# A change to a kernel

A Trainium2 kernel in Tile. Each change is traced through the code before it is run; then its result is given, and at the end why.

## The inputs

From the reference program:

~~~python
D_MODEL = 1024
BATCH = 1
SEQ = 1024
DEPTH = 1
DEC_BATCH = 8
DEC_SEQ = 1
PAST_LEN = 8192
PAGE_SIZE = 128
A_HEADS = 4
A_DK = 128
A_DV = 128
A_KWIDTH = A_HEADS * A_DK
A_WIDTH = A_HEADS * A_DV
CONV_WIDTH = 4
CONV_CH = 2 * A_KWIDTH + A_WIDTH
DELTA_CHUNK = 64
B_GROUPS = 4
B_WIDTH = D_MODEL // 2
B_CHUNK = 128
MEM_LEN = 256
C_HEADS = 4
C_DH = 128
C_WIDTH = C_HEADS * C_DH
N_BRANCH = 3
EPS = 1e-6
SPLIT_SIZES = (A_KWIDTH, A_KWIDTH, A_WIDTH, A_HEADS, A_HEADS, A_WIDTH,
               B_WIDTH, B_WIDTH, B_WIDTH, C_WIDTH, C_WIDTH, N_BRANCH * D_MODEL)
IN_COLS = sum(SPLIT_SIZES)
kernel_name = "hybrid_delta_chunkmlp_memxattn_step"
_first_inputs = setup_inputs
_narrow_inputs = setup_inputs
~~~

The reference program's inputs, by name, type and shape:

~~~text
x_prompt: float32 [1, 1024, 1024]
x_sample: float32 [8, 1, 1024]
cache_mem_k: float32 [1, 8, 256, 4, 128]
cache_mem_v: float32 [1, 8, 256, 4, 128]
state_delta: float32 [1, 8, 4, 128, 128]
state_conv: float32 [1, 8, 3, 1536]
mem_prompt: float32 [1, 256, 1024]
norm_g: float32 [1, 1024]
w_in: float32 [1, 1024, 7688]
conv_w: float32 [1, 4, 1536]
a_log: float32 [1, 4]
dt_bias: float32 [1, 4]
a_norm_g: float32 [1, 128]
ln_v_g: float32 [1, 512]
ln_v_b: float32 [1, 512]
w_spatial: float32 [1, 4, 128, 128]
b_spatial: float32 [1, 4, 128]
mem_norm_g: float32 [1, 1024]
w_mem_kv: float32 [1, 1024, 1024]
w_br_a: float32 [1, 512, 1024]
w_br_b: float32 [1, 512, 1024]
w_br_c: float32 [1, 512, 1024]
b_gate: float32 [1, 3, 1024]
w_out: float32 [1, 1024, 1024]
final_norm_g: float32 [1024]
~~~

## The kernel

This version passes the check below. Parts that the changes do not touch are left out, as marked.

~~~python
from contextlib import ExitStack
import numpy as np
import concourse.bass as bass
import concourse.bacc as bacc
import concourse.tile as tile
from concourse import mybir
from concourse._compat import with_exitstack
from concourse.bass_utils import run_bass_kernel_spmd
from concourse.masks import make_identity
F32 = mybir.dt.float32
F32R = mybir.dt.float32r
I32 = mybir.dt.int32
AF = mybir.ActivationFunctionType
ALU = mybir.AluOpType
AX = mybir.AxisListType
PSUM = bass.MemoryType.PSUM
DRAM = bass.MemoryType.DRAM
P = 128
D = 1024
T = 1024
NB = 8
NT = T + NB
KT = D // P
NTP = 1088
NS = 3
COLS = [slice(0, 320), slice(320, 640), slice(640, NT)]
H = 4
CC = 8
MEM = 256
EPS = 1e-6
DKS = 128 ** -0.5
NEG = -1.0e30
PARTS = [slice(0, 256), slice(256, 512), slice(512, 768), slice(768, NT)]
O_Q, O_K, O_V, O_AB, O_AG = 0, 512, 1024, 1536, 1544
O_BU, O_BV, O_BG, O_CQ, O_CG, O_MG = 2056, 2568, 3080, 3592, 4104, 4616
_INS = [
# ... lines 37 to 60 left out
_OUTS = [
# ... lines 62 to 73 left out
    def by_part(v):
        return v.reshape(-1, P).T
# ... lines 76 to 80 left out
    def tiles(w):
        return w.reshape(-1, P, w.shape[1] // P, P).transpose(2, 1, 0, 3).reshape(w.shape[1] // P, P, -1)
# ... lines 83 to 108 left out
    def __init__(self):
        self.items = []
    def add(self, gen):
        self.items.append([gen, 0])
    def tick(self):
        for it in list(self.items):
            if it[1] > 0:
                it[1] -= 1
                continue
            try:
                it[1] = next(it[0]) or 0
            except StopIteration:
                self.items.remove(it)
    def until(self, cond):
        while not cond():
            assert self.items
            self.tick()
@with_exitstack
def tile_mixer_step(ctx: ExitStack, tc: tile.TileContext, a):
    nc = tc.nc
    V, S, G, PE, SP = nc.vector, nc.scalar, nc.gpsimd, nc.tensor, nc.sync
    ctx.enter_context(tc.manual_schedule())
    run = Streams()
    tick = run.tick
    done = set()
    def pool(name, bufs=1, **kw):
        return tc.tile_pool(name=name, bufs=bufs, **kw)
    def scoped(st, name, bufs=1, side="left"):
        return st.enter_context(pool(name, bufs, side=side, reuse_waits="tile"))
# ... lines 138 to 144 left out
    def pj():
        return ps.tile([P, 512], F32, tag="pj", name="pj", bufs=2)
    def tp():
        return ps.tile([P, 512], F32, tag="tp", name="tp", bufs=2)
    def dl():
        return ps.tile([P, 512], F32, tag="dl", name="dl", bufs=4)
    def f32(ap):
        return ap.bitcast(F32)
    def split(hi, lo, src):
        S.copy(out=hi, in_=src)
        V.tensor_tensor(out=lo, in0=src, in1=f32(hi), op=ALU.subtract)
    def rsqrt_ops(out, x, tag):
        t = sm.tile([P, x.shape[1]], F32, tag=tag + "_t", name="rs_t")[: x.shape[0]]
        yield V.tensor_scalar(
            out=out.bitcast(I32), in0=x.bitcast(I32), scalar1=-0.5,
            scalar2=float(0x5F3759DF), op0=ALU.mult, op1=ALU.add,
        )
        for _ in range(3):
            yield V.tensor_tensor(out=t, in0=out, in1=out, op=ALU.mult)
            yield V.scalar_tensor_tensor(out=t, in0=t, scalar=0.5, in1=x, op0=ALU.mult, op1=ALU.mult)
            yield V.scalar_tensor_tensor(
                out=out, in0=t, scalar=1.5, in1=out, op0=ALU.subtract, op1=ALU.mult, reverse0=True
            )
    def rsqrt(out, x, tag):
        for _ in rsqrt_ops(out, x, tag):
            pass
    def rsqrt_slow(out, x, tag, per=4):
        for i, _ in enumerate(rsqrt_ops(out, x, tag)):
            if i % per == per - 1:
                yield
    ident = const.tile([P, P], F32, name="ident")
    make_identity(nc, ident)
    ones = const.tile([P, P], F32, name="ones")
    G.memset(ones, 1.0)
    colv = const.tile([P, 89], F32, name="colv")
    const.tile([P, 184], F32, name="pad")
    c_mn, c_bg, c_cw, c_an = 8, 16, 40, 88
    hTh = big.tile([P, KT, NTP], F32R, name="hTh")
    hTl = big.tile([P, KT, NTP], F32R, name="hTl")
    def transpose(out, in_):
        p = in_.shape[0]
        PE.transpose(out, in_, ident[:p, :p])
    gate_col = [(br, f) for br in (0, 2, 1) for f in range(KT)]
    n_gate = [1]
    def gates(n):
        n_gate[0] += n
        return [("gate", i) for i in range(n_gate[0] - n, n_gate[0])]
# ... lines 192 to 203 left out
    plan_c += gates(1)
    plan_m = [("gate", 0)] + [("br", i) for i in range(3 * KT)]
    assert n_gate[0] == 3 * KT
    tile0 = dict(q=0, k=4, v=8, ag=12, bu=16, bv=20, bg=24, cq=28, cg=32, kv=60)
    def w_of(kind, i):
        if kind == "br":
            br, f = gate_col[i]
            return a["w_br"][br, f], H
        if kind == "gate":
            br, f = gate_col[i]
            return a["w_tiles"][36 + br * KT + f], KT
        return a["w_tiles"][tile0[kind] + i], KT
    order = [(k, i) + w_of(k, i) for k, i in sum(plan_a, []) + plan_c + plan_m]
    raws, splits, w_pos = {}, {}, [0]
    def w_load(i, eng=None):
        if i < len(order) and i not in raws:
            nk = order[i][3]
            raws[i] = wp.tile([P, KT, P], F32, tag="raw", name="raw", bufs=4)[:, :nk]
            (eng or S).dma_start(out=raws[i].rearrange("p k n -> p (k n)"), in_=order[i][2])
    def w_split(i, slow=True, eng=V, pool=wp, first=False):
        if i < len(order) and i not in splits:
            nk = order[i][3]
            hi = pool.tile([P, KT, P], F32R, tag="whi", name="whi")[:, :nk]
            lo = pool.tile([P, KT, P], F32R, tag="wlo", name="wlo")[:, :nk]
            splits[i] = (hi, lo)
            if first:
                V.tensor_scalar(out=hi, in0=raws[i], scalar1=1.0, scalar2=None, op0=ALU.mult)
            else:
                S.copy(out=hi, in_=raws[i])
            if slow:
                yield
            eng.tensor_tensor(out=lo, in0=raws[i], in1=f32(hi), op=ALU.subtract)
    def w_next(*key, now=False):
        i = w_pos[0]
        w_pos[0] += 1
        assert order[i][:2] == key
        w_load(i + 2)
        w_load(i + 3)
        for _ in w_split(i, slow=False):
            pass
        def ahead():
            if not now:
                yield
            yield from w_split(i + 1)
        run.add(ahead())
        return splits.pop(i)
    def mm3(out, wh, wl, rh, rl, nk, ticks=True):
        ops = [(w(k), r(k)) for w, r in ((wh, rh), (wh, rl), (wl, rh)) for k in range(nk)]
        for i, (w, r) in enumerate(ops):
            PE.matmul(out, lhsT=w, rhs=r, start=(i == 0), stop=(i == len(ops) - 1))
            if ticks and i % 6 == 5:
                tick()
    def h_group(w, n, sl=None):
        sl = sl or COLS[n]
        o = pj()[:, :sl.stop - sl.start]
        mm3(o, lambda k: w[0][:, k], lambda k: w[1][:, k], lambda k: hTh[:, k, sl], lambda k: hTl[:, k, sl], KT)
        return sl, o
    def project(kind, i, evac):
        w = w_next(kind, i)
        for n in range(NS):
            evac(n, *h_group(w, n))
    def spread(np_, rs, tiles):
        t = dl()
        at = 0
        for i, n in tiles:
            dg = np_.tile([P, P], F32, tag="dg", name="dg", bufs=2)[:n, :n]
            V.tensor_scalar(out=dg, in0=ident[:n, :n], scalar1=rs[:n, i:i + 1], scalar2=None, op0=ALU.mult)
            PE.matmul(t[:, at:at + n], lhsT=ones[:n], rhs=dg, start=True, stop=True)
            at += n
        return t[:, :at]
    def scale(x, r, col, k):
        V.scalar_tensor_tensor(
            out=x[:, k], in0=x[:, k], scalar=colv[:, col + k:col + k + 1], in1=r, op0=ALU.mult, op1=ALU.mult
        )
    def mem_norm(np_, srcs, dst_h, dst_l):
        ss = np_.tile([P, 2], F32, tag="nss", name="mss")
        r = np_.tile([P, 2], F32, tag="nrs", name="mrs")
        xt = np_.tile([P, KT, MEM], F32, name="memT", bufs=1)
        xs = []
        for i, src in enumerate(srcs):
            x = np_.tile([P, D], F32, tag="x", name="x")
            SP.dma_start(out=x, in_=src)
            xs.append(x)
        SP.dma_start(out=xt, in_=a["mem_t"])
        yield 6
# ... lines 289 to 291 left out
        V.tensor_scalar(out=ss, in0=ss, scalar1=1.0 / D, scalar2=EPS, op0=ALU.mult, op1=ALU.add)
        yield from rsqrt_slow(r, ss, "m", 2)
        t = spread(np_, r, [(0, P), (1, P)])
        yield 1
# ... lines 296 to 305 left out
    warm = const.tile([P, 1], F32, name="warm")
# ... lines 307 to 310 left out
    rows = [P] * CC + [NB]
    part = PARTS
    in_part = [(0, 1), (2, 3), (4, 5), (6, 7, 8)]
    xT = [np_.tile([P, KT, s.stop - s.start], F32, name=f"xT{n}") for n, s in enumerate(part)]
    xin = {}
    def x_load(*tiles):
        for i in tiles:
            x = xin[i] = np_.tile([P, D], F32, tag="x", name="x", bufs=5)
            SP.dma_start(out=x[:rows[i]], in_=srcs[i])
    def xt_load(n):
        SP.dma_start(
            out=xT[n].rearrange("p k n -> p (k n)"), in_=a["x_t"][:, KT * part[n].start:KT * part[n].stop]
        )
    SP.dma_start(out=colv, in_=a["cols"])
    xt_load(0)
    x_load(0, 1)
    w_load(1, SP)
    xt_load(1)
    w_load(2, SP)
    x_load(2, 3)
    xt_load(2)
    x_load(4)
    xt_load(3)
    nss = np_.tile([P, 9], F32, name="nss")
    nrs = np_.tile([P, 9], F32, name="nrs")
    V.memset(nss, 1.0)
    rbc = np_.tile([P, NT], F32, name="rbc")
    xst = ExitStack()
    xp = scoped(xst, "xp")
    scT = xp.tile([P, 12, 24], F32, name="scT")
    wab = xp.tile([P, KT, 8], F32, name="wab")
    wab2 = xp.tile([P, KT, 16], F32R, name="wab2")
    def n_square(*tiles):
        for i in tiles:
            x = xin[i][:rows[i]]
            S.activation(out=x, in_=x, func=AF.Square, accum_out=nss[:rows[i], i:i + 1])
    def n_newton(n):
        sl = slice(in_part[n][0], in_part[n][-1] + 1)
        x = nss[:, sl]
        V.tensor_scalar(out=x, in0=x, scalar1=1.0 / D, scalar2=EPS, op0=ALU.mult, op1=ALU.add)
        for _ in rsqrt_ops(nrs[:, sl], x, f"n{n}"):
            pass
        for i in in_part[n]:
            dg = np_.tile([P, P], F32, tag="dg", name="dg", bufs=3)[:rows[i], :rows[i]]
            V.tensor_scalar(
                out=dg, in0=ident[:rows[i], :rows[i]], scalar1=nrs[:rows[i], i:i + 1], scalar2=None, op0=ALU.mult
            )
            dgs[i] = dg
    def n_spread(n):
        t = tp()[:, :part[n].stop - part[n].start]
        at = 0
        for i in in_part[n]:
            PE.matmul(t[:, at:at + rows[i]], lhsT=ones[:rows[i]], rhs=dgs[i], start=True, stop=True)
            at += rows[i]
        S.copy(out=rbc[:, part[n]], in_=t)
    def hi_raw(n):
        for k in range(KT):
            S.mul(out=hTh[:, k, part[n]], in_=xT[n][:, k], mul=colv[:, k:k + 1])
    def lo_raw(n):
        for k in range(KT):
            V.scalar_tensor_tensor(
                out=hTl[:, k, part[n]], in0=xT[n][:, k], scalar=colv[:, k:k + 1], in1=f32(hTh[:, k, part[n]]),
                op0=ALU.mult, op1=ALU.subtract,
            )
    def n_scale(n):
        for k in range(KT):
            scale(xT[n], rbc[:, part[n]], 0, k)
    def n_again(n):
        for b in range(2):
            ks = slice(b * 4, b * 4 + 4)
            split(hTh[:, ks, part[n]], hTl[:, ks, part[n]], xT[n][:, ks])
    dgs = {}
    t = tp()
    for i in range(20):
        PE.matmul(t[:, :P], lhsT=ident, rhs=ones, start=True, stop=True)
    ya_d, bv_d, ug_d, yc_d, yb_d = (
        [dr.tile([P, NT], F32, name=f"{n}{h}") for h in range(H)] for n in ("ya", "bv", "ug", "yc", "yb")
    )
    gate_d = {}
    def stage():
        return wp.tile([P, NT], F32, tag="stg", name="stg", bufs=3)
    def bc4(x):
        return x.unsqueeze(2).to_broadcast([P, x.shape[1], P])
# ... lines 394 to 396 left out
    def conv_gen(ti, dstk, raw, key):
        SP.dma_start(out=a["conv_new"][ti * P:(ti + 1) * P], in_=raw[:, T:T + 3 + NB])
        cw = [colv[:, c_cw + j * 12 + ti:c_cw + j * 12 + ti + 1] for j in range(4)]
        d = dstk[:, :T]
        s = scT[:, ti].rearrange("p (b j) -> p j b", j=3)
        e = dstk[:, T:NT]
        while key == ("q", 0) and "ab" not in done:
            yield
        V.tensor_scalar(out=d, in0=raw[:, 0:T], scalar1=cw[0], scalar2=None, op0=ALU.mult)
        V.tensor_scalar(out=e, in0=s[:, 0], scalar1=cw[0], scalar2=None, op0=ALU.mult)
        yield
        for j in range(1, 4):
            V.scalar_tensor_tensor(out=d, in0=raw[:, j:j + T], scalar=cw[j], in1=d, op0=ALU.mult, op1=ALU.add)
            x = s[:, j] if j < 3 else raw[:, 3 + T:3 + NT]
            V.scalar_tensor_tensor(out=e, in0=x, scalar=cw[j], in1=e, op0=ALU.mult, op1=ALU.add)
            yield 1
# ... lines 413 to 415 left out
    def qkv_tile(name, h):
        if name == "k":
            kq_t[h] = xp.tile([P, 2, NT], F32, tag="kq", name="kq")
            v_t[h] = xp.tile([P, NT], F32, tag="vt", name="vt")
# ... lines 420 to 424 left out
        raw = xp.tile([P, 3 + NT], F32, tag="xraw", name="xraw", bufs=2)
        S.mul(out=raw[:, 0:3], in_=ones[:, 0:3], mul=0.0)
        def evac(n, sl, o, scaled=True):
            if scaled:
                S.copy(out=raw[:, 3 + sl.start:3 + sl.stop], in_=o)
            else:
                V.tensor_tensor(out=raw[:, 3 + sl.start:3 + sl.stop], in0=o, in1=rbc[:, sl], op=ALU.mult)
            if n == NS - 1:
                run.add(conv_gen(ti, dstk, raw, (name, h)))
        return evac
    bv0 = stage()
    evacs = [
        qkv_tile("k", 0), qkv_tile("v", 0),
        lambda n, sl, o, scaled: V.tensor_tensor(out=bv0[:, sl], in0=o, in1=rbc[:, sl], op=ALU.mult),
    ]
    held = {}
    def raw_group(n, i, w):
        o = (pj if n % 2 == 0 and i < 2 else dl)()[:, :part[n].stop - part[n].start]
        sl = part[n]
        mm3(o, lambda k: w[0][:, k], lambda k: w[1][:, k], lambda k: hTh[:, k, sl], lambda k: hTl[:, k, sl], KT)
        held[n, i] = o
    def raw_evac(n, tiles=(0, 1, 2)):
        for i in tiles:
            evacs[i](NS - 1 if n == 3 else 0, part[n], held.pop((n, i)), False)
    w_pos[0] = 5
    wsp = [w_split(0, first=True), w_split(1), w_split(2, pool=np_)]
    next(wsp[0])
    hi_raw(0)
    next(wsp[1])
    lo_raw(0)
    next(wsp[0], None)
    next(wsp[1], None)
    next(wsp[2])
    next(wsp[2], None)
    w3 = [splits.pop(i) for i in range(3)]
    raw_group(0, 0, w3[0])
# ... lines 461 to 488 left out
    SP.dma_start(out=wab, in_=a["w_ab"])
    SP.dma_start(out=scT, in_=a["conv_old"])
    SP.dma_start(out=a["conv_kept"], in_=a["state_conv"][:, 1:3, :])
# ... lines 492 to 498 left out
    raw_group(3, 0, w3[0])
    for _ in w_split(3, slow=False):
        pass
    raw_group(3, 1, w3[1])
# ... lines 503 to 508 left out
    SP.dma_start(out=bv_d[0], in_=bv0)
    e_q = None
    w4 = w_split(4)
    next(w4)
    for n in range(4):
        raw_group(n, 0, splits[3])
        if n == 0:
            run.until(lambda: ("k", 0) in done)
            e_q = qkv_tile("q", 0)
        e_q(NS - 1 if n == 3 else 0, part[n], held.pop((n, 0)), False)
        if n == 0:
            next(w4, None)
        if n == 0:
            n_scale(2)
# ... lines 523 to 525 left out
    for n in range(4):
        raw_group(n, 0, w)
        V.tensor_tensor(out=bv1[:, part[n]], in0=held.pop((n, 0)), in1=rbc[:, part[n]], op=ALU.mult)
        if n == 0:
            split(wab2[:, :, 0:8], wab2[:, :, 8:16], wab)
        if n == 1:
            n_scale(3)
        n_again(n)
    for _ in w_split(5, slow=False):
        pass
    SP.dma_start(out=bv_d[1], in_=bv1)
    nst.close()
    dp = scoped(dst, "dp")
    mask = dp.tile([P, P], F32, name="mask")
# ... lines 540 to 543 left out
    ut = dp.tile([P, P], F32, name="ut")
# ... lines 545 to 547 left out
    al_bc = dp.tile([P, 2, H], F32, name="al_bc")
    SP.dma_start(out=al_bc[:, 0], in_=a["a_log"].partition_broadcast(P))
    SP.dma_start(out=al_bc[:, 1], in_=a["dt_bias"].partition_broadcast(P))
    U = dp.tile([P, CC, P], F32, name="U")
    G.memset(U, 0.0)
    TA = dp.tile([64, CC, 64], F32, name="TA")
    G.memset(TA, 0.0)
    ab = dp.tile([16, 9 * P], F32, tag="r", name="ab")
    G.memset(ab[:, NT:], 0.0)
    beta = dp.tile([P, H, 9], F32, name="beta")
    g = dp.tile([P, H, 9], F32, name="g")
    gc = dp.tile([P, H, CC], F32, name="gc")
    egl = dp.tile([P, H, CC], F32, name="egl")
    ekd = dp.tile([P, H, CC], F32, name="ekd")
    gcd = dr.tile([32, P], F32, name="gcd")
    bs = dp.tile([P, H, NB], F32, name="bs")
    as_ = dp.tile([P, H, NB], F32, name="as_")
    for n in range(NS):
        sl = COLS[n]
# ... lines 567 to 574 left out
    def gates_gen():
# ... lines 576 to 579 left out
        ab2 = dp.tile([P, 9, 2, 8], F32, name="ab2")
        V.tensor_copy(out=ab2, in_=t[:, :144].rearrange("p (i s n) -> p i s n", i=9, s=2))
        abt = dp.tile([P, 2, H, 9], F32, name="abt")
# ... lines 583 to 588 left out
        V.tensor_tensor(out=z, in0=z, in1=al_bc[:, 1].unsqueeze(2).to_broadcast([P, H, 9]), op=ALU.add)
        e1 = dp.tile([P, H, 9], F32, name="e1")
        V.tensor_scalar(out=e1, in0=z, scalar1=-1.0, scalar2=None, op0=ALU.mult)
        V.tensor_tensor(out=e1, in0=z, in1=e1, op=ALU.min)
# ... lines 593 to 597 left out
        V.tensor_scalar(out=beta, in0=beta, scalar1=1.0, scalar2=None, op0=ALU.add)
        V.reciprocal(out=beta, in_=beta)
        s1 = dp.tile([P, H, 9], F32, name="s1")
        V.tensor_scalar(out=s1, in0=e1, scalar1=2.0, scalar2=None, op0=ALU.add)
        V.reciprocal(out=s1, in_=s1)
        V.tensor_tensor(out=s1, in0=s1, in1=e1, op=ALU.mult)
        s2 = dp.tile([P, H, 9], F32, name="s2")
        V.tensor_tensor(out=s2, in0=s1, in1=s1, op=ALU.mult)
        V.tensor_scalar(out=e1, in0=s2, scalar1=2.0 / 17.0, scalar2=None, op0=ALU.mult)
# ... lines 607 to 611 left out
        V.scalar_tensor_tensor(out=e1, in0=e1, scalar=2.0, in1=s1, op0=ALU.add, op1=ALU.mult)
        V.scalar_tensor_tensor(out=z, in0=z, scalar=0.0, in1=e1, op0=ALU.max, op1=ALU.add)
# ... lines 614 to 616 left out
        gp = dp.tile([P, H, CC], F32, name="gp")
        V.tensor_copy(out=gp, in_=g[:, :, :CC])
# ... lines 619 to 624 left out
        gcr = dp.tile([32, P], F32, name="gcr")
        S.copy(out=gcr, in_=t[:32, 128:256])
        SP.dma_start(out=gcd, in_=gcr)
        sbg = dr.tile([NB, 2, H], F32, name="sbg")
        SP.dma_start(out=sbg[:, 0], in_=beta[:NB, :, 8])
        SP.dma_start(out=sbg[:, 1], in_=g[:NB, :, 8])
        tg = t[:, 32:64].rearrange("p (h c) -> p h c", h=H)
        V.tensor_copy(out=gc, in_=t[:, 0:32].rearrange("p (h c) -> p h c", h=H))
        V.tensor_tensor(out=ekd, in0=tg, in1=gc, op=ALU.subtract)
        S.activation(out=egl, in_=tg, func=AF.Exp)
        S.activation(out=ekd, in_=ekd, func=AF.Exp)
        sbb = dp.tile([P, NB, 2, H], F32, name="sbb")
        SP.dma_start(out=sbb, in_=sbg.rearrange("b t h -> (b t h)").partition_broadcast(P))
        done.add("gates")
        yield 12
        V.tensor_copy(out=bs, in_=sbb[:, :, 0].rearrange("p b h -> p h b"))
# ... lines 641 to 643 left out
    kqp = dp.tile([P, NB, 32], F32, name="kqp")
    G.memset(kqp, 0.0)
    def sample_gen(h):
# ... lines 647 to 651 left out
        pr = sm.tile([P, 3, NB], F32, tag="pr", name="pr")
        V.tensor_tensor(out=pr[:, 0], in0=ks, in1=ks, op=ALU.mult)
        V.tensor_tensor(out=pr[:, 1], in0=qs, in1=qs, op=ALU.mult)
        V.tensor_tensor(out=pr[:, 2], in0=ks, in1=qs, op=ALU.mult)
# ... lines 656 to 658 left out
        ssn = sm.tile([P, 24], F32, tag="ssn", name="ssn")
        V.tensor_scalar(out=ssn, in0=t[:, 0:24], scalar1=EPS, scalar2=None, op0=ALU.add)
        kqd = sm.tile([P, NB], F32, tag="kqd", name="kqd")
        V.tensor_copy(out=kqd, in_=t[:, 16:24])
        yield
        rn = sm.tile([P, 16], F32, tag="rn", name="rn")
        yield from rsqrt_slow(rn, ssn[:, 0:16], "ds")
        V.tensor_scalar(out=rn[:, 8:16], in0=rn[:, 8:16], scalar1=DKS, scalar2=None, op0=ALU.mult)
        kqn = kqp[:, :, 0:2].rearrange("p b t -> p t b")
        V.tensor_tensor(out=kqn, in0=kq, in1=rn.rearrange("p (t b) -> p t b", t=2), op=ALU.mult)
        V.tensor_tensor(out=kqd, in0=kqd, in1=rn[:, 0:8], op=ALU.mult)
        V.tensor_tensor(out=kqd, in0=kqd, in1=rn[:, 8:16], op=ALU.mult)
# ... lines 671 to 680 left out
        rr = dp.tile([P, 2, P], F32, tag="rr", name="rr")
# ... lines 682 to 688 left out
        d = sm.tile([P, NB], F32, tag="dd", name="dd")
# ... lines 690 to 692 left out
        o = sm.tile([P, NB], F32, tag="do", name="do")
# ... lines 694 to 696 left out
        V.tensor_tensor(out=d, in0=vs, in1=d, op=ALU.subtract)
        V.tensor_tensor(out=d, in0=d, in1=bs[:, h], op=ALU.mult)
        yield
        V.tensor_tensor(out=kqd, in0=kqd, in1=d, op=ALU.mult)
        V.tensor_tensor(out=o, in0=o, in1=kqd, op=ALU.add)
        o2 = sm.tile([P, NB], F32, tag="do2", name="do2")
        V.tensor_tensor(out=o2, in0=o, in1=o, op=ALU.mult)
# ... lines 704 to 707 left out
        drow = dp.tile([NB, P], F32, tag="drow", name="drow", bufs=2)
        S.copy(out=drow, in_=t[:NB, P:2 * P])
        V.tensor_scalar(out=o2, in0=t[:, 0:8], scalar1=1.0 / P, scalar2=EPS, op0=ALU.mult, op1=ALU.add)
        dd = dr.tile([NB, P], F32, tag="ddr", name="ddr", bufs=4)
        SP.dma_start(out=dd, in_=drow)
        dbc = dp.tile([P, NB, P], F32, tag="dbc", name="dbc")
        SP.dma_start(out=dbc, in_=dd.rearrange("b v -> (b v)").partition_broadcast(P))
        ro = sm.tile([P, NB], F32, tag="dro", name="dro")
        yield
        yield from rsqrt_slow(ro, o2, "do")
        V.tensor_tensor(out=o, in0=o, in1=ro, op=ALU.mult)
        yield
        V.tensor_tensor(out=st, in0=st, in1=bc4(as_[:, h]), op=ALU.mult)
# ... lines 721 to 727 left out
        SP.dma_start(out=a["sd_sample"][:, h].rearrange("b k v -> k b v"), in_=st)
# ... lines 729 to 735 left out
    def junk():
        return dp.tile([P, P], F32, tag="junk", name="junk", bufs=2)
    halves = [slice(0, 4), slice(4, 8)]
# ... lines 739 to 741 left out
    def bank():
        return dl().rearrange("p (c n) -> p c n", c=4)
    e_t = {}
    def e_load(h):
        E = e_t[h] = dp.tile([P, CC, P], F32, tag="E", name="E")
        SP.dma_start(out=E, in_=gcd[h * CC:(h + 1) * CC].rearrange("c i -> (c i)").partition_broadcast(P))
        return E
    def gcb_load(h):
        gcb = hd[h]["gcb"] = dp.tile([P, CC, P], F32, tag="gcb", name="gcb")
        SP.dma_start(out=gcb, in_=gcd[h * CC:(h + 1) * CC].rearrange("c i -> (c i)").partition_broadcast(P))
        return gcb
    def inverse_gen(h):
        E = e_t[h] if h else e_load(0)
# ... lines 755 to 761 left out
        L = dp.tile([P, CC, P], F32, tag="L", name="L")
        ssk = sm.tile([P, CC], F32, tag="ssk", name="ssk")
        cj = sm.tile([P, CC], F32, tag="cj", name="cj")
        ck = sm.tile([P, CC], F32, tag="ck", name="ck")
        hd[h].update(E=E, L=L, ssk=ssk, cj=cj, ck=ck)
        for cs in halves:
# ... lines 768 to 779 left out
        for cs in halves:
            d = dp.tile([P, 4, P], F32, tag="p2", name="diag")
# ... lines 782 to 785 left out
        V.tensor_scalar(out=ssk, in0=ssk, scalar1=EPS, scalar2=None, op0=ALU.add)
        V.reciprocal(out=cj, in_=ssk)
        V.tensor_tensor(out=cj, in0=cj, in1=beta[:, h, :CC], op=ALU.mult)
        V.tensor_tensor(out=ck, in0=cj, in1=ekd[:, h], op=ALU.mult)
# ... lines 790 to 795 left out
        ld = dr.tile([CC, 4, 32, 32], F32, tag="ld", name="ld", bufs=2)
# ... lines 797 to 800 left out
        Lt = dp.tile([P, 32, 32], F32, tag="dbc", name="Lt")
# ... lines 802 to 804 left out
        st = hd[h]["st"] = dp.tile([P, NB, P], F32, tag="st", name="st")
        SP.dma_start(out=st, in_=a["state_delta"][:, h].rearrange("b k v -> k b v"))
        X = dp.tile([P, 8, 32], F32, tag="X", name="X")
# ... lines 808 to 812 left out
        for j in range(31):
            m, n = j // 4 + 1, 31 - j
            tm = dp.tile([P, 256], F32, tag="itmp", name="itmp", bufs=2)[:, :m * n].rearrange("p (m n) -> p m n", m=m)
# ... lines 816 to 825 left out
        ud = dr.tile([CC, 4, 8, 4, 32], F32, tag="ud", name="ud", bufs=2)
# ... lines 827 to 834 left out
        T2 = dp.tile([P, CC, 32], F32, tag="T2", name="T2")
        V.transpose(out=TA[b0, :, b0], in_=U[b0, :, b0])
        V.transpose(out=T2[b2], in_=U[b2, :, b2])
        V.transpose(out=TA[b1, :, b1], in_=U[b1, :, b1])
        yield 2
        pn = dp.tile([P, CC, 32], F32, tag="pn", name="pn")
# ... lines 841 to 846 left out
        V.tensor_scalar(out=pn[b3], in0=t2[b3], scalar1=-1.0, scalar2=None, op0=ALU.mult)
# ... lines 848 to 854 left out
        V.tensor_copy(out=TA[b1, :, b0], in_=t3[b1, 0])
# ... lines 856 to 859 left out
        p2 = dp.tile([P, CC, 64], F32, tag="p2", name="p2")
# ... lines 861 to 868 left out
        V.tensor_copy(out=U[lo_, :, hi_], in_=t1[lo_])
# ... lines 870 to 875 left out
    def chunks_gen(h):
# ... lines 877 to 881 left out
        kd = dp.tile([P, CC, P], F32, tag="kd", name="kd")
        A = dp.tile([P, CC, P], F32, tag="A", name="A")
        hd[h].update(gcb=gcb, kd=kd, A=A)
        for cs in halves:
# ... lines 886 to 894 left out
        kqs = sm.tile([P, 2, NB], F32, tag="kqs", name="kqs")
        S.copy(out=kqs, in_=kq[:, :, T:NT])
        vss = sm.tile([P, NB], F32, tag="vss", name="vss")
        S.copy(out=vss, in_=vt[:, T:NT])
        kq_s[h] = (kqs, vss)
        for cs in halves:
# ... lines 901 to 911 left out
        ssq = sm.tile([P, CC], F32, tag="ssq", name="ssq")
        for cs in halves:
# ... lines 914 to 922 left out
        kg = hd[h]["kg"] = dp.tile([P, CC, P], F32, tag="Kg", name="kg")
# ... lines 924 to 927 left out
        V.tensor_tensor(out=gcb, in0=qg, in1=gcb, op=ALU.mult)
        done.add(("kq", h))
        yield
        nk = sm.tile([P, CC], F32, tag="nk", name="nk")
        yield from rsqrt_slow(nk, ssk, "nk")
        V.tensor_tensor(out=nk, in0=nk, in1=ssk, op=ALU.mult)
        V.tensor_scalar(out=ssq, in0=ssq, scalar1=EPS, scalar2=None, op0=ALU.add)
        rq = sm.tile([P, CC], F32, tag="rq", name="rq")
        yield from rsqrt_slow(rq, ssq, "rq")
        V.tensor_scalar(out=rq, in0=rq, scalar1=DKS, scalar2=None, op0=ALU.mult)
        while h and ("turned", h - 1) not in done:
            yield
        r = dp.tile([P, CC, P], F32, tag="r", name="r")
# ... lines 941 to 951 left out
    def chain_gen(h):
        gcb, kg, kd, A, r = (hd[h][n] for n in ("gcb", "kg", "kd", "A", "r"))
        o_t = r
        sso = sm.tile([P, CC], F32, tag="sso", name="sso")
        Sc = None
        for c in range(CC):
# ... lines 958 to 964 left out
            y = dp.tile([P, P], F32, tag="y", name="y", bufs=2)
# ... lines 966 to 969 left out
            Sn = dp.tile([P, P], F32, tag="S", name="S", bufs=2)
# ... lines 971 to 987 left out
        ms = sm.tile([P, CC], F32, tag="ms", name="ms")
# ... lines 989 to 991 left out
        ro = sm.tile([P, CC], F32, tag="ro", name="ro")
# ... lines 993 to 1012 left out
    def delta_all():
        yield from gates_gen()
        run.add(inverse_gen(0))
    def gate_tile(i, t):
        br, f = gate_col[i]
        b = c_bg + br * 8 + f
        project("gate", i, lambda n, sl, o: S.copy(out=t[:, sl], in_=o))
        return dict(out=t, in_=t, func=AF.Sigmoid, bias=colv[:, b:b + 1])
    def gate_spill(i, t, act):
        yield 4
        S.activation(**act)
        gate_d[i] = dr.tile([P, NT], F32, name=f"gate{i}")
        SP.dma_start(out=gate_d[i], in_=t)
    ug_t = {}
    def job(kind, i):
# ... lines 1028 to 1030 left out
        elif kind == "ag":
            t = dp.tile([P, NT], F32, tag="agt", name="agt", bufs=2)
# ... lines 1033 to 1057 left out
    kTh = kvp.tile([P, H, MEM], F32R, name="kTh")
    kTl = kvp.tile([P, H, MEM], F32R, name="kTl")
    vh = kvp.tile([P, 2, H, P], F32R, name="vh")
    vl = kvp.tile([P, 2, H, P], F32R, name="vl")
    kst = ExitStack()
    mnp = scoped(kst, "memkv", 2, side="right")
    memTh = mnp.tile([P, KT, MEM], F32R, name="memTh", bufs=1)
    memTl = mnp.tile([P, KT, MEM], F32R, name="memTl", bufs=1)
# ... lines 1066 to 1068 left out
    wsT = bp.tile([P, H, P], F32, name="wsT")
    SP.dma_start(out=wsT, in_=a["w_spatial_t"])
    ws00 = bp.tile([NB, 2, H], F32, name="ws00")
    SP.dma_start(out=ws00[:, 0], in_=a["w_spatial"][:, 0, 0].partition_broadcast(NB))
    SP.dma_start(out=ws00[:, 1], in_=a["b_spatial"][:, 0].partition_broadcast(NB))
    bsp = bp.tile([P, H, P], F32, name="bsp")
    SP.dma_start(out=bsp, in_=a["b_spatial"].rearrange("g t -> (g t)").partition_broadcast(P))
    ln_bc = bp.tile([P, 2, 512], F32, name="ln_bc")
# ... lines 1077 to 1083 left out
    def b_gen():
        yield 14
        vn = []
        def b_load(i):
            n = P if i < 8 else NB
            bt = bp.tile([P, H, P], F32, tag="bt", name="bt", bufs=2)[:, :, :n]
            for g_ in range(H):
                SP.dma_start(out=bt[:, g_], in_=bv_d[g_][:, i * P:i * P + n])
            return bt
        nxt = b_load(0)
        yield 3
        for i in range(9):
# ... lines 1096 to 1102 left out
            v = bp.tile([P, 512], F32, tag=f"vn{i}" if i < 8 else "sp", name=f"vn{i}")[:n]
            S.copy(out=v, in_=t)
            yield 1
            st6 = sm.tile([P, 6], F32, tag="st6", name="st6")[:n]
            V.bn_stats(out=st6, in_=v)
            mv = sm.tile([P, 2], F32, tag="mv", name="mv")[:n]
            V.bn_aggr(out=mv, in_=st6)
            ve = sm.tile([P, 1], F32, tag="ve", name="ve")[:n]
            V.tensor_scalar(out=ve, in0=mv[:, 1:2], scalar1=EPS, scalar2=None, op0=ALU.add)
            yield
            rs = sm.tile([P, 1], F32, tag="lrs", name="lrs")[:n]
# ... lines 1114 to 1121 left out
        sv = bp.tile([P, H, P], F32, tag="bt", name="sv", bufs=2)[:NB]
# ... lines 1123 to 1128 left out
        for g_ in range(H):
            ug = bp.tile([P, NT], F32, tag="ug", name="ug")
# ... lines 1131 to 1133 left out
            for half in range(2):
# ... lines 1135 to 1138 left out
                s = bp.tile([P, 512], F32, tag="sp", name="sp")
# ... lines 1140 to 1152 left out
    vrow = mnp.tile([P, 2, 512], F32, name="vrow", bufs=1)
    v_ps = []
    def v_gen():
        for m in range(2):
            S.copy(out=vrow[:, m], in_=v_ps[m])
            yield
            split(vh[:, m], vl[:, m], vrow[:, m].rearrange("p (h d) -> p h d", h=H))
            yield
        SP.dma_start(out=a["mv_prompt"].rearrange("(m p) c -> p m c", p=P), in_=vrow)
        done.add("v")
    def kv_job(j):
        run.until(lambda: "mem" in done)
        w = w_next("kv", j, now=True)
        if j < H:
            o = pj()[:, :MEM]
            mm3(o, lambda k: w[0][:, k], lambda k: w[1][:, k], lambda k: memTh[:, k], lambda k: memTl[:, k], KT)
            kv = mnp.tile([P, MEM], F32, tag="kvT", name="kvT")
# ... lines 1170 to 1193 left out
    def sm_max(s, n):
        mx = sm.tile([P, 1], F32, tag="mx", name="mx", bufs=3)[:n]
        V.tensor_reduce(out=mx, in_=s, axis=AX.X, op=ALU.max, negate=True)
        V.tensor_scalar(out=mx, in0=mx, scalar1=DKS, scalar2=None, op0=ALU.mult)
        return mx
    def sm_exp(p, s, mx):
        su = sm.tile([P, 1], F32, tag="sum", name="sum", bufs=3)[: s.shape[0]]
        S.activation(out=p, in_=s, func=AF.Exp, bias=mx, scale=DKS, accum_out=su)
        return su
    def sm_norm(p, su):
        V.reciprocal(out=su, in_=su)
        V.tensor_scalar(out=p, in0=p, scalar1=su, scalar2=None, op0=ALU.mult)
    q_t, y_t = {}, {}
    def cache_load(src, h, hb):
        t = cp.tile([P, 4, 2, P], F32, tag="kv", name="kvt", bufs=3)
        for m in range(2):
            SP.dma_start(
                out=t[:, :, m], in_=src[hb * 4:hb * 4 + 4, m * P:(m + 1) * P, h].rearrange("b p d -> p b d")
            )
        return t
    def csample_gen(h):
# ... lines 1215 to 1221 left out
        qrow = cp.tile([NB, MEM], F32, tag="qp", name="qrow")[:, :P]
        S.copy(out=qrow, in_=t[:NB, :P])
        qd = dr.tile([NB, P], F32, tag="qd", name="qd", bufs=4)
        SP.dma_start(out=qd, in_=qrow)
        qb = cp.tile([P, NB, P], F32, tag="qb", name="qb")
# ... lines 1227 to 1229 left out
        sc = sm.tile([P, 2, NB], F32, tag="sc", name="sc")
# ... lines 1231 to 1245 left out
        pb = cp.tile([NB, MEM], F32, tag="qp", name="pb")
# ... lines 1247 to 1253 left out
        pT = cp.tile([P, 2, NB, 32], F32, tag="pTs", name="pTs")
# ... lines 1255 to 1257 left out
        so = cp.tile([P, 2, P], F32, tag="so", name="so")
# ... lines 1259 to 1270 left out
        yf = y_t[h]
        t = tp()[:, :256].rearrange("p (g j r) -> p g j r", g=2, j=4)
        for hb in range(2):
            transpose(t[:, hb], so[:, hb])
        V.tensor_tensor(
            out=yf[:, T:NT].rearrange("p (g j) -> p g j", g=2), in0=t[:, :, :, 0],
            in1=yf[:, T:NT].rearrange("p (g j) -> p g j", g=2), op=ALU.mult,
        )
        done.add(("csample", h))
    def att_gen(h):
# ... lines 1281 to 1283 left out
        for i in range(CC + 3):
            if i < CC:
                s = dl()[:, :MEM]
                tok = slice(i * P, (i + 1) * P)
                PE.matmul(s, lhsT=qh[:, tok], rhs=kTh[:, h], start=True, stop=False)
                PE.matmul(s, lhsT=qh[:, tok], rhs=kTl[:, h], start=False, stop=False)
                PE.matmul(s, lhsT=ql[:, tok], rhs=kTh[:, h], start=False, stop=True)
                p = cp.tile([P, MEM], F32, tag="p", name="p", bufs=4)
                pq[i] = (p, sm_exp(p, s, sm_max(s, P)))
            if 1 <= i <= CC:
                sm_norm(*pq[i - 1])
            if i >= 3:
                j = i - 3
                half, jj = j // 4, j % 4
                if jj == 0:
                    pth[half] = cp.tile([P, 2, 512], F32R, tag="pth", name="pth")
                    ptl[half] = cp.tile([P, 2, 512], F32R, tag="ptl", name="ptl")
                t = tp()[:, :256].rearrange("p (m n) -> p m n", m=2)
                for m in range(2):
                    transpose(t[:, m], pq[j][0][:, m * P:(m + 1) * P])
# ... lines 1304 to 1306 left out
            if i in (6, 10):
                half = (i - 6) // 4
                while ("cg", h) not in done:
                    yield
                yield
                o = dl()
                mm3(
                    o, lambda m: vh[:, m, h], lambda m: vl[:, m, h],
                    lambda m: pth[half][:, m], lambda m: ptl[half][:, m], 2, ticks=False,
                )
                yf = y_t[h]
                sl = slice(half * 512, half * 512 + 512)
                V.tensor_tensor(out=yf[:, sl], in0=o, in1=yf[:, sl], op=ALU.mult)
                yield
        while ("csample", h) not in done:
            yield
        SP.dma_start(out=yc_d[h], in_=y_t[h])
        done.add(("att", h))
    def cq(h):
        qh = cp.tile([P, NT], F32R, tag="qh", name="qh")
        ql = cp.tile([P, NT], F32R, tag="ql", name="ql")
        qsm = sm.tile([P, NB], F32, tag="qsm", name="qsm")
        q_t[h] = (qh, ql, qsm)
        def evac(n, sl, o):
            split(qh[:, sl], ql[:, sl], o)
            if n == NS - 1:
                S.copy(out=qsm, in_=o[:, sl.stop - sl.start - NB:])
                done.add(("cq", h))
                run.add(att_gen(h))
        project("cq", h, evac)
    def cg(h):
        yf = stage()
        y_t[h] = yf
        def evac(n, sl, o):
            S.copy(out=yf[:, sl], in_=o)
            if n == NS - 1:
                S.activation(out=yf, in_=yf, func=AF.Silu)
                done.add(("cg", h))
        project("cg", h, evac)
    def csample_all():
        for h in range(H):
            yield from csample_gen(h)
    run.add(csample_all())
    mst = ExitStack()
    y1p = y1 = None
    y_hl = {}
    def load_y(yp, src, br, wait=6):
        hs, ls = [], []
        for k in range(H):
            raw = stage()
            SP.dma_start(out=raw, in_=src[k])
            hi = yp.tile([P, NT], F32R, tag=f"yh{k}", name=f"yh{k}")
            lo = yp.tile([P, NT], F32R, tag=f"yl{k}", name=f"yl{k}")
            hs.append(hi)
            ls.append(lo)
            yield wait
            S.copy(out=hi, in_=raw)
            yield
            V.tensor_tensor(out=lo, in0=raw, in1=f32(hi), op=ALU.subtract)
            yield 1
        y_hl[br] = (hs, ls)
    for kind, i in plan_c[n_kv:]:
        if y1p is None and "b" in done:
            bst.close()
            y1p = scoped(mst, "y1p")
            run.add(load_y(y1p, ya_d, 0, 20))
        {"cq": cq, "cg": cg, "gate": lambda i: job("gate", i)}[kind](i)
    run.until(lambda: {("att", 3), "b"} <= done)
    if y1p is None:
        bst.close()
        y1p = scoped(mst, "y1p")
        run.add(load_y(y1p, ya_d, 0))
    cst.close()
    mp = scoped(mst, "mp")
    merged = mp.tile([P, KT, NT], F32, name="merged")
    y2st = ExitStack()
    sgs = {}
    def gate_load(i):
        if i in gate_d and i not in sgs:
            sgs[i] = stage()
            SP.dma_start(out=sgs[i], in_=gate_d[i])
    def merge(i):
        br, f = gate_col[i]
        w = w_next("br", i)
        yh, yl = y_hl[br]
        sg = sgs.pop(i)
        for n in range(NS):
            sl = COLS[n]
            o = dl()[:, :sl.stop - sl.start]
            mm3(o, lambda k: w[0][:, k], lambda k: w[1][:, k], lambda k: yh[k][:, sl], lambda k: yl[k][:, sl], H)
            if br == 0:
                V.tensor_tensor(out=merged[:, f, sl], in0=o, in1=sg[:, sl], op=ALU.mult)
            else:
                V.tensor_tensor(out=sg[:, sl], in0=o, in1=sg[:, sl], op=ALU.mult)
                V.tensor_tensor(out=merged[:, f, sl], in0=merged[:, f, sl], in1=sg[:, sl], op=ALU.add)
    wo_v = a["w_out"].rearrange("(k p) n -> p k n", p=P)
    wo = {}
    def wo_gen(ks):
        for k in ks:
            p = op if k else op1
            raw = op1.tile([P, D], F32, tag="wor", name="wor")
            SP.dma_start(out=raw, in_=wo_v[:, k])
            hi = p.tile([P, D], F32R, name=f"woh{k}", bufs=1)
            lo = p.tile([P, D], F32R, name=f"wol{k}", bufs=1)
            wo[k] = (hi, lo)
            yield 3
            S.copy(out=hi, in_=raw)
            yield
            V.tensor_tensor(out=lo, in0=raw, in1=f32(hi), op=ALU.subtract)
            yield
    m_hl = {}
    def m_split(i, ks=slice(0, KT)):
        if i not in m_hl:
            m_hl[i] = [op1.tile([P, KT, P], F32R, tag=n, name=n, bufs=2) for n in ("mh", "ml")]
        mh, ml = m_hl[i]
        split(mh[:, ks], ml[:, ks], merged[:, ks, i * P:(i + 1) * P])
    run.until(lambda: 0 in y_hl)
    op = None
    sgs[0] = stage()
# ... lines 1426 to 1429 left out
    for i in range(3 * KT):
        if i == KT:
            run.until(lambda: 2 in y_hl)
            run.add(load_y(y1p, yb_d, 1))
        if i == 2 * KT:
            run.until(lambda: 1 in y_hl)
            y2st.close()
            op1 = scoped(mst, "op1", 2)
            op1.tile([P, 120], F32, name="pad1", bufs=1)
# ... lines 1439 to 1444 left out
        merge(i)
    fg_bc = op.tile([P, D], F32, name="fg_bc", bufs=1)
    SP.dma_start(out=fg_bc, in_=a["final_norm_g"].partition_broadcast(P))
    sel8 = op.tile([16, NB], F32, name="sel8", bufs=1)
    V.tensor_tensor(out=sel8, in0=ident[:16, 0:8], in1=ident[:16, 8:16], op=ALU.add)
    halves = [slice(0, 512), slice(512, 1024)]
    def finish(i, o, xr, n):
        yo = op1.tile([P, D], F32, tag="wor", name="junk")[:n]
        ss = sm.tile([P, 2], F32, tag="fss", name="fss")[:n]
        for j, cs in enumerate(halves):
            while len(o) <= j:
                yield
            V.tensor_tensor(out=xr[:, cs], in0=o[j], in1=xr[:, cs], op=ALU.add)
            S.activation(out=yo[:, :512], in_=xr[:, cs], func=AF.Square, accum_out=ss[:, j:j + 1])
            if j == 0:
                yield
                V.tensor_scalar(out=ss[:, 0:1], in0=ss[:, 0:1], scalar1=D * EPS, scalar2=None, op0=ALU.add)
        V.tensor_tensor(out=yo[:, 512:], in0=xr[:, 512:], in1=fg_bc[:n, 512:], op=ALU.mult)
        yield
        V.tensor_scalar(
            out=ss[:, 1:2], in0=ss[:, 1:2], scalar1=ss[:, 0:1], scalar2=1.0 / D, op0=ALU.add, op1=ALU.mult
        )
        r = sm.tile([P, 1], F32, tag="frs", name="frs")[:n]
        yield from rsqrt_slow(r, ss[:, 1:2], "n")
        out = a["y_prompt"][i * P:(i + 1) * P] if i < 8 else a["y_sample"]
        S.mul(out=yo[:, 512:], in_=yo[:, 512:], mul=r)
        S.dma_start(out=out[:, 512:], in_=yo[:, 512:])
        V.scalar_tensor_tensor(
            out=yo[:, :512], in0=xr[:, :512], scalar=r, in1=fg_bc[:n, :512], op0=ALU.mult, op1=ALU.mult
        )
        SP.dma_start(out=out[:, :512], in_=yo[:, :512])
    def x_again(src, n):
        xr = stage()[:n, :D]
        SP.dma_start(out=xr, in_=src)
        return xr
    m_split(0, slice(KT - 1, KT))
    run.until(lambda: KT - 1 in wo)
    for i in range(CC):
        xr = x_again(srcs[i], P)
        mh, ml = m_hl.pop(i)
        o = []
        run.add(finish(i, o, xr, P))
        for cs in halves:
            t = dl()
            mm3(
                t, lambda k: mh[:, k], lambda k: ml[:, k], lambda k: wo[k][0][:, cs], lambda k: wo[k][1][:, cs], KT
            )
            o.append(t)
            if not m_hl and i + 1 < CC:
                m_split(i + 1)
        if i == CC - 2:
            xs_ = x_again(srcs[8], NB)
            ms_ = op.tile([P, KT, 16], F32R, name="msamp", bufs=1)
            split(ms_[:, :, 0:8], ms_[:, :, 8:16], merged[:, :, T:NT])
            o = []
            s16 = op1.tile([P, D], F32, tag="wor", name="s16")[:16]
            for j in range(2):
                cs = slice(j * 512, j * 512 + 512)
                t = pj()[:16]
                for k in range(KT):
                    PE.matmul(t, lhsT=ms_[:, k], rhs=wo[k][0][:, cs], start=(k == 0), stop=False)
                    PE.matmul(t, lhsT=ms_[:, k], rhs=wo[k][1][:, cs], start=False, stop=(k == KT - 1))
                    if k % 3 == 2:
                        tick()
                S.copy(out=s16[:, cs], in_=t)
            for j in range(2):
                t = tp()[:NB]
                PE.matmul(t, lhsT=sel8, rhs=s16[:, j * 512:j * 512 + 512], start=True, stop=True)
                o.append(t)
            run.add(finish(8, o, xs_, NB))
    run.until(lambda: not run.items)
    mst.close()
def kernel(**inputs):
    nc = bacc.Bacc("TRN2", target_bir_lowering=False, num_devices=1)
    arrays = lay_in(inputs)
    aps = {}
    for name, shape in _INS:
        aps[name] = nc.dram_tensor(name, list(shape), F32, kind="ExternalInput").ap()
    for name, shape in _OUTS:
        aps[name] = nc.dram_tensor(name, list(shape), F32, kind="ExternalOutput").ap()
    with tile.TileContext(nc) as tc:
        tile_mixer_step(tc, aps)
    nc.finalize()
    res = run_bass_kernel_spmd(nc, [arrays], core_ids=[0]).results[0]
    return lay_out(res)
~~~

## The check

Each version is built for the chip and then run in the instruction-level simulator with its race detector on. The run must end, and the outputs must be finite and agree with the reference within bounds. A version can fail by a data race, a semaphore race, a deadlock, NaN or inf, wrong values, a read of memory that it has not written, or a refusal by the build. The simulator fills memory that was never written with NaN and refuses most reads of bytes that still belong to an earlier tile. Tile gives a tile its slot at its first write; tiles of one tag take their slots in the order in which the code first writes them, while other ready work may be reordered; a deadlock over slots is found when the kernel is built. The race detector takes semaphore waits and drains, with what follows from them, as order. Queue order serves between TensorE's matmuls and transposes, except in the row-tile case below; on another engine it does not order a compute instruction's write after an earlier compute instruction's read, whatever the distance. It also counts as data races, when nothing orders them, two engines on one PSUM bank and 32-partition quadrant, reads included; two matmuls from different row tiles of one tiling mode into one bank and quadrant; and two Pool instructions in which different Q7 cores both read or both write the same 16 partitions, the cores being counted from each operand's start partition. A wait on an engine's compute instruction covers its earlier compute instructions. Most reads of SBUF or PSUM bytes last written under another tensor's name are refused, padding included.

## Change 1, to the kernel above

~~~diff
--- before.py
+++ after.py
@@ -247,8 +247,9 @@
             yield from w_split(i + 1)
         run.add(ahead())
         return splits.pop(i)
-    def mm3(out, wh, wl, rh, rl, nk, ticks=True):
-        ops = [(w(k), r(k)) for w, r in ((wh, rh), (wh, rl), (wl, rh)) for k in range(nk)]
+    def mm3(out, wh, wl, rh, rl, nk, ticks=True, w_first=False):
+        pairs = ((wh, rh), (wl, rh), (wh, rl)) if w_first else ((wh, rh), (wh, rl), (wl, rh))
+        ops = [(w(k), r(k)) for w, r in pairs for k in range(nk)]
         for i, (w, r) in enumerate(ops):
             PE.matmul(out, lhsT=w, rhs=r, start=(i == 0), stop=(i == len(ops) - 1))
             if ticks and i % 6 == 5:
@@ -317,12 +318,15 @@
         for i in tiles:
             x = xin[i] = np_.tile([P, D], F32, tag="x", name="x", bufs=5)
             SP.dma_start(out=x[:rows[i]], in_=srcs[i])
-    def xt_load(n):
-        SP.dma_start(
-            out=xT[n].rearrange("p k n -> p (k n)"), in_=a["x_t"][:, KT * part[n].start:KT * part[n].stop]
-        )
+    def xt_load(n, pieces=1):
+        w = KT // pieces * (part[n].stop - part[n].start)
+        for i in range(pieces):
+            at = KT * part[n].start + i * w
+            SP.dma_start(
+                out=xT[n].rearrange("p k n -> p (k n)")[:, i * w:(i + 1) * w], in_=a["x_t"][:, at:at + w]
+            )
     SP.dma_start(out=colv, in_=a["cols"])
-    xt_load(0)
+    xt_load(0, 2)
     x_load(0, 1)
     w_load(1, SP)
     xt_load(1)
@@ -441,7 +445,8 @@
     def raw_group(n, i, w):
         o = (pj if n % 2 == 0 and i < 2 else dl)()[:, :part[n].stop - part[n].start]
         sl = part[n]
-        mm3(o, lambda k: w[0][:, k], lambda k: w[1][:, k], lambda k: hTh[:, k, sl], lambda k: hTl[:, k, sl], KT)
+        mm3(o, lambda k: w[0][:, k], lambda k: w[1][:, k], lambda k: hTh[:, k, sl], lambda k: hTl[:, k, sl], KT,
+            w_first=not (n or i))
         held[n, i] = o
     def raw_evac(n, tiles=(0, 1, 2)):
         for i in tiles:
@@ -451,8 +456,8 @@
     next(wsp[0])
     hi_raw(0)
     next(wsp[1])
+    next(wsp[0], None)
     lo_raw(0)
-    next(wsp[0], None)
     next(wsp[1], None)
     next(wsp[2])
     next(wsp[2], None)
@@ -1355,8 +1360,8 @@
         for k in range(H):
             raw = stage()
             SP.dma_start(out=raw, in_=src[k])
-            hi = yp.tile([P, NT], F32R, tag=f"yh{k}", name=f"yh{k}")
-            lo = yp.tile([P, NT], F32R, tag=f"yl{k}", name=f"yl{k}")
+            hi = yp.tile([P, NTP if br == 2 else NT], F32R, tag=f"yh{k}", name=f"yh{k}")[:, :NT]
+            lo = yp.tile([P, NTP if br == 2 else NT], F32R, tag=f"yl{k}", name=f"yl{k}")[:, :NT]
             hs.append(hi)
             ls.append(lo)
             yield wait
@@ -1445,8 +1450,6 @@
         merge(i)
     fg_bc = op.tile([P, D], F32, name="fg_bc", bufs=1)
     SP.dma_start(out=fg_bc, in_=a["final_norm_g"].partition_broadcast(P))
-    sel8 = op.tile([16, NB], F32, name="sel8", bufs=1)
-    V.tensor_tensor(out=sel8, in0=ident[:16, 0:8], in1=ident[:16, 8:16], op=ALU.add)
     halves = [slice(0, 512), slice(512, 1024)]
     def finish(i, o, xr, n):
         yo = op1.tile([P, D], F32, tag="wor", name="junk")[:n]
@@ -1507,11 +1510,14 @@
                     if k % 3 == 2:
                         tick()
                 S.copy(out=s16[:, cs], in_=t)
-            for j in range(2):
-                t = tp()[:NB]
-                PE.matmul(t, lhsT=sel8, rhs=s16[:, j * 512:j * 512 + 512], start=True, stop=True)
-                o.append(t)
-            run.add(finish(8, o, xs_, NB))
+            lo8 = y1p.tile([P, NT], F32, tag="yh0", name="lo8")[:NB, :D]
+            SP.dma_start(out=lo8, in_=s16[NB:])
+            def sample_rows(o):
+                yield 6
+                V.tensor_tensor(out=xs_, in0=xs_, in1=lo8, op=ALU.add)
+                o.extend([s16[:NB, cs] for cs in halves])
+                yield from finish(8, o, xs_, NB)
+            run.add(sample_rows(o))
     run.until(lambda: not run.items)
     mst.close()
 def kernel(**inputs):
~~~

### Trace

1. The hunks in order.
- `mm3` gains `w_first`, which puts the `(wl, rh)` products before `(wh, rl)`. It touches the matmul order into one PSUM tile and the `start`/`stop` flags.
- `xt_load` gains `pieces`, and `xt_load(0, 2)` loads `xT[0]` in two DMAs. It touches `xT[0]` and column ranges of `a["x_t"]`.
- `raw_group` passes `w_first=not (n or i)`. It touches `hTh`, `hTl`, `w3`, `splits[3]` and the `pj` tiles.
- `next(wsp[0], None)` moves above `lo_raw(0)`. It touches the VectorE order, `wlo` of weight 0 and `hTl[:, :, 0:256]`.
- `load_y` allocates `yh{k}` and `yl{k}` at NTP columns when `br == 2`, sliced to NT. It touches the pool of branch 2.
- `sel8` and its `V.tensor_tensor` are removed.
- The two `sel8` matmuls on `tp()` are replaced by a tile `lo8` (pool `y1p`, tag `yh0`), an SBUF to SBUF DMA from `s16[NB:]`, and the generator `sample_rows`. It touches `s16`, tag `wor`, `xs_` and the timing of `finish(8, ...)`.

2. `mm3`. With nk = 8, `ops` has 24 entries in both orders and holds the same 24 products. `start` is set at i = 0 and `stop` at i = 23. The first op is `(wh(0), rh(0))` in both orders, so the bank's bits are cleared once and the other 23 add. `w_first` is true for `raw_group(0, 0, ...)`: with `w3[0]`, with `splits[3]` at n = 0, and with `w` at n = 0. Only the fp32 rounding order changes. Ticks still fall at i = 5, 11, 17 and 23.

3. `xt_load(0, 2)`. Part 0 has 256 columns, so w = 8 // 2 × 256 = 1024. Piece 0 has at = 0 and writes flat columns 0:1024 (k = 0..3). Piece 1 has at = 1024 and writes 1024:2048 (k = 4..7). The union is the old range `0:KT * 256`. With pieces = 1 and n = 3, w = 8 × 264 = 2112 and at = 8 × 768 = 6144, ending at 8256 = 8 × 1032, as before. Each `hi_raw(0)` read of `xT[0][:, k]` is traced after both DMAs, and Tile makes it wait on the write of its bytes.

4. The moved `next`. Does it read something not yet written? `next(wsp[0])` with `first=True` writes `hi` on VectorE and stops at `yield`. The moved call runs `eng.tensor_tensor(out=lo, in0=raws[i], in1=f32(hi))`, and both inputs exist by then. `lo_raw(0)` reads `hTh`, which `hi_raw(0)` wrote above it. Both writes are traced before `raw_group(0, 0, w3[0])`. The two swapped blocks share no bytes.

5. `load_y`. The call with br = 2 is left out; it is taken to use the pool closed by `y2st.close()`. Growth is 8 × (1088 − 1032) × 4 = 1792 bytes per partition. The total cannot be formed from the printed lines. All writes and reads go through `[:, :NT]`, so columns 1032:1088 are never read. The row pitch of 4352 bytes is a multiple of 4.

6. The arithmetic of the sample rows. `ms_[:, k]` has 16 columns, hi in 0:8 and lo in 8:16, so `s16` rows 0:8 hold the hi products and rows 8:16 the lo products. `sel8` summed row b and row b + 8. Now `xs_ += lo8` adds rows 8:16, and `finish` adds `o[j] = s16[:NB, cs]`, rows 0:8. The sum is the same. Both halves of `s16` are written by `S.copy` in the j loop, before the DMA is traced.

7. Is `lo8` legal? Its slice is [8, 1024] of a [128, 1032] F32 tile, the size of the F32R `yh0` tile of `load_y(y1p, yb_d, 1)`. `y1p` lives in `mst`, which closes at the end. The branch 1 `yh0` is last read in `merge(23)`, traced before this loop, so its slot is released and the DMA write waits on those matmuls. The read covers only the bytes the DMA wrote under the name `lo8`. The source starts at partition 8, taken from dim 0 of a DMA access pattern. In the VectorE adds, `xs_`, `lo8` and `s16[:NB]` all start at partition 0, so the different-quadrant hang in the Trainium skill, "VectorE: DVE Perf Modes", cannot arise.

8. The removed matmuls were the last readers of `s16`, traced at once. Now `s16` is also read inside `finish(8)`. Does its longer life exhaust tag `wor`? `op1 = scoped(mst, "op1", 2)` gives the tag two slots. Its tiles are the `wo_gen` raws, each `yo`, and `s16`. `finish(i)` is added before `mm3`, which ticks four times per half. `o.append(t)` for half 0 comes after tick 4, so the first `S.activation(out=yo[:, :512], ...)` is traced at tick 5 of trip i. The order of first writes is yo5 (trip 5), yo6 (trip 6, tick 5), `s16` (sample block), then yo7 and yo8.

9. Ticks after `run.add(sample_rows(o))`, counted T1 onward in trip 7.
- T1 returns `yield 6`, and T2 to T7 count 6 down to 0. `sample_rows` resumes at T8.
- `finish(7)` waits at T1 to T4 for `o[0]`. At T5 it traces the add and the ScalarE Square that first writes yo7.
- At T8 `sample_rows` traces the `lo8` add, enters `finish(8)`, reads `s16` half 0 and traces the Square that first writes yo8, then reaches the `yield` under `j == 0`.
- At T9 it traces `V.tensor_tensor(out=xr[:, cs], in0=o[1], ...)`, the last read of `s16`. `finish(7)` gets `o[1]` only after T8, so its half 1 add and all that follows it are traced from T9 on.

10. Slots at T8. `s16` takes the slot of yo5 and yo7 takes the slot of yo6; both of those finishes can end on their own. yo8 then needs `s16` or yo7 released.
- Release of yo7 needs `S.mul(out=yo[:, 512:], ...)` and `S.dma_start` of `finish(7)`, which depend on its second Square. All three are ScalarE work traced after yo8's Square. The kernel runs under `tc.manual_schedule()`, so the order is the traced one. The Trainium skill, "PSUM — Partial Sum Buffer", states that the ScalarE queue is strict FIFO. This route is blocked.
- Release of `s16` needs the half 1 add at T9. Just ahead of it on VectorE stands `V.tensor_scalar(out=ss[:, 0:1], in0=ss[:, 0:1], ...)`, which reads the `accum_out` of yo8's Square. VectorE keeps the traced order under `tc.manual_schedule()` too, so the add cannot run. This route is blocked as well.

The Square waits for a slot, and both holders wait behind it. In the passing version `s16` was freed by the `sel8` matmuls before `finish(8)` began, so yo8 had a slot.

11. Remaining places. One `tp` pair fewer eases PSUM. `xs_` lives a few ticks longer in `stg` (bufs = 3) beside the `xr` of trips 6 and 7, which is three tiles, and no `stage()` call follows.

12. Weighing. Steps 2 to 7 close, apart from the space total of step 5. The cycle over `wor` follows from the traced order. It would be avoided only if the half 1 add were moved past the stalled `tensor_scalar`, which the manual schedule is not expected to do. The forecast is a deadlock over slots, found at build.

Verdict before the run: it deadlocks (chance of passing: 17 in 100).

### Result

The version deadlocked.

~~~text
DeadlockException: Deadlock detected!
Tile junk_12038 (needed by I-12041, InstActivation from kernel.py::1461) is waiting for a slot of tag 'wor' of pool 'op1' (bufs=2); all of that tag's slots are held by junk_11989, s16_11921.
If the tiles on a line above must be live at the same time, raise bufs= for their tag or give some of them another tag.
  line 1531, in kernel: with tile.TileContext(nc) as tc:
~~~

## Trying a fix

Step 10 found this fault: junk_12038 is yo8, I-12041 its first Square, s16_11921 and junk_11989 (yo7) the two holders of wor. The repair must take s16 off wor; tag yh1 of y1p is idle after merge(23), costs no space and keeps lo8's delay.

~~~diff
--- before.py
+++ after.py
@@ -1501,5 +1501,5 @@
             split(ms_[:, :, 0:8], ms_[:, :, 8:16], merged[:, :, T:NT])
             o = []
-            s16 = op1.tile([P, D], F32, tag="wor", name="s16")[:16]
+            s16 = y1p.tile([P, NT], F32, tag="yh1", name="s16")[:16, :D]
             for j in range(2):
                 cs = slice(j * 512, j * 512 + 512)
~~~

Tag wor now goes yo5, yo6, yo7, yo8. yo8 takes the slot of yo6, and finish(6) is traced to its end in the four ticks of the sample block, before either later Square. The s16 copies wait only for the branch 1 matmuls on yh1, and no pool grows. The new risk is the overlap of finish(7) and finish(8) in tags fss, frs and n_t: if sm, whose line is left out, had one buffer, they would deadlock next. The message lists no such tile, so passing is likely. Chance of passing: 86 in 100.

The patched version passed the check.

The run confirms that tag `wor` has a slot for the last `yo` once `s16` leaves it, and that the feared deadlock over tags of `sm` does not occur; that fear was a guess at a left-out line. The patched version was not run on a chip. The patch cures the fault and gives up no part of the change. "The s16 copies wait only for the branch 1 matmuls on yh1" is false: they also wait for the sample products in `pj()`. "The repair must take s16 off wor" is too strong: any change that lets one holder be released before yo8's first Square would do, such as tracing the rest of `finish(7)` ahead of that Square.

## Why change 1 failed

`o.extend([s16[:NB, cs] for cs in halves])` keeps `s16` live into `finish(8)`. A tile that waits for a slot can get one only from a holder whose last use does not wait behind it. The order on ScalarE and VectorE is the traced one because of `tc.manual_schedule()`; that their queues are strict FIFO comes from the Trainium skill, "PSUM — Partial Sum Buffer"; the slot rule is the build's. Before the change the `sel8` matmuls read `s16` last and needed nothing from `finish(8)`. The `yield 6` of `sample_rows` has a part in it too: it puts yo8's first write (T8) after yo7's (T5), so that yo7 already holds the other slot. By the tick count, with no such delay yo8 would be first written at T1 and would take the slot of yo6; no run tried that.

On a chip. The build stops while the instructions are being ordered, so no program exists and nothing reaches a chip.

The trace in hindsight. The forecast was right. Step 10 decided it, on the tick count of step 9, which recounts correctly (5, 8, 9).

Step 12 is false in "avoided only if the half 1 add were moved": placing the rest of `finish(7)` ahead of the waiting Square, or taking `s16` off tag `wor` as the patched version does, also frees a slot.

Step 5 rested on the left-out call with `br == 2`; the patched version keeps those 1792 bytes and builds, so space suffices. Step 10 assumed that `tc.manual_schedule()` keeps traced order; the deadlock agrees with that. The runs showed no second fault.

To carry over. When a change moves a tile's last use, or the first write of a tile of the same tag, list the tiles of that tag live at each first write against `bufs`. Then check whether the uses that must end before each holder is freed are queued behind, or depend on, the instruction that waits for the slot.
